# A change to a kernel

A Trainium2 kernel in raw Bass. Each change is traced through the code before it is run; then its result is given, and at the end why.

## The inputs

From the reference program:

~~~python
D_MODEL = 2048
BATCH = 1
SEQ = 256
DEPTH = 2
GRID_W = 64
CTX_LEN = 256
HEAD_DIM = 128
N_Q_HEADS = 8
N_KV_HEADS = 2
Q_PER_KV = N_Q_HEADS // N_KV_HEADS
ATTN_W = N_Q_HEADS * HEAD_DIM
KV_W = N_KV_HEADS * HEAD_DIM
Q_BLOCK = 128
ATTN_SCALE = HEAD_DIM ** -0.5
ROPE_THETA = 10000.0
AXIS_DIM = HEAD_DIM // 2
N_FREQ = AXIS_DIM // 2
CONV_CH = 1024
CONV_WIDTH = 31
CHUNK = 128
SGU_W = D_MODEL
SGU_GROUPS = 8
SGU_GW = SGU_W // SGU_GROUPS
EV_SPLITS = [KV_W, 2 * KV_W, 2 * KV_W + ATTN_W, 2 * KV_W + 2 * ATTN_W,
             2 * KV_W + 2 * ATTN_W + 2 * CONV_CH]
EV_IN = 2 * KV_W + 2 * ATTN_W + 3 * CONV_CH
EV_MIX = ATTN_W + CONV_CH
OD_IN = 3 * SGU_W
N_EVEN = (DEPTH + 1) // 2
N_ODD = DEPTH // 2
EPS = 1e-6
_first_inputs = first_inputs
_narrow_inputs = first_inputs
DEPTH_2 = 1
ATTN_HEADS = 8
ATTN_HEAD_DIM = 128
ATTN_WIDTH = ATTN_HEADS * ATTN_HEAD_DIM
SSM_WIDTH = D_MODEL // 4
SSM_GROUP = 16
SSM_GROUPS = SSM_WIDTH // SSM_GROUP
SSM_STATE = 64
DT_MIN = 1e-3
def setup_inputs(seed=0):
    out = dict(first_inputs(seed))
    for name, value in second_inputs(seed + 1).items():
        if name != "x":
            out[name + "_2"] = value
    return out
def setup_inputs(seed=0):
    import zlib
    import numpy as np
    out = dict(_drawn_inputs(seed))
    spreads = {}
    factors = {'b_ada_2': 8.0,
     'norm1_w_2': 8.0,
     'b_forget_2': 8.0,
     'q_norm_w_2': 8.0,
     'k_norm_w_2': 8.0,
     'ssm_A_re_2': 64.0,
     'ssm_A_im_2': 64.0,
     'ssm_log_dt_2': 64.0,
     'ssm_B_re_2': 64.0,
     'ssm_B_im_2': 64.0,
     'ssm_C_re_2': 64.0,
     'ssm_C_im_2': 64.0,
     'ssm_D_2': 8.0,
     'w_glu_2': 8.0,
     'b_glu_2': 8.0,
     'w_ssm_up_2': 3.148,
     'norm2_w_2': 8.0,
     'w_peer_q_2': 4.836,
     'peer_sub_keys_2': 4.858,
     'peer_u_2': 5.439,
     'peer_v_2': 4.847}
    for name, (base, spread) in spreads.items():
        noise = np.random.default_rng([zlib.crc32(name.encode()), seed]).standard_normal(out[name].shape)
        drawn = base * np.exp(spread * noise) if base else spread * noise
        out[name] = __import__('jax').numpy.asarray(drawn.astype(out[name].dtype))
    for name, factor in factors.items():
        out[name] = (out[name] * factor).astype(out[name].dtype)
    return out
~~~

## The kernel

This version passes the check below. Parts that the changes do not touch are left out, as marked.

~~~python
from contextlib import ExitStack
import concourse.bass as bass
from concourse import mybir
from concourse.alu_op_type import AluOpType as ALU
import numpy as np
F32 = mybir.dt.float32
U32 = mybir.dt.uint32
ACT = mybir.ActivationFunctionType
AX = mybir.AxisListType.X
P = 128
TOK = 256
D = 2048
DT = D // P
EPS = 1e-6
CHUNK = 2048
SLOTS = 4
HEADS = 8
HD = 128
KV = 2
CONV_T = 8
CONV_W = 31
PADW = TOK + CONV_W - 1
SEL = 16
NSLOT = HEADS * SEL
# ... lines 25 to 38 left out
HALF = D // 2
# ... lines 40 to 42 left out
_mid = float(np.floor((2 * np.pi - _hi) * 2.0 ** 20) / 2.0 ** 20)
TURN = (_hi, _mid, 2 * np.pi - _hi - _mid)
HALF_TURN = 3.1415925
LN2 = float(np.log(2.0))
LN2_HI = float(np.floor(LN2 * 2.0 ** 14) / 2.0 ** 14)
# ... lines 48 to 54 stand in the diff
CHUNK0, UNIT0 = {}, {}
_c = _u = 0
for _n, _k, _g in STREAM:
    CHUNK0[_n], UNIT0[_n] = _c, _u
# ... lines 59 to 63 left out
for _n, _k, _g in STREAM:
# ... lines 65 to 80 left out
VEC = {}
# ... lines 82 to 149 left out
def build(nc, xT, ctxT, consts, conds, vecs, weights, first, ada, keysT, wsT, bs, peer_u, v_rows, v_blocks, out):
    x_kept = nc.dram_tensor("x_kept", (P, 2 * D), F32).ap()
    with ExitStack() as ctx:
        def sb(name, shape, dt=F32):
            return ctx.enter_context(nc.sbuf_tensor(name, shape, dt))
        def sem(name):
            return ctx.enter_context(nc.semaphore(name))
# ... lines 157 to 159 left out
        proj = sb("proj", [P, 48, TOK])
        ring = sb("ring", [P, SLOTS, CHUNK])
# ... lines 162 to 164 left out
        sq = sb("sq", [P, DT * TOK])
        att = sb("att", [P, CONV_T * PADW])
# ... lines 167 to 172 left out
        small = sb("small", [P, 192])
# ... lines 174 to 178 left out
        M = ctx.enter_context(nc.psum_tensor("M", [P, 2048], F32))
        G = [ctx.enter_context(nc.psum_tensor(f"G{i}", [P, 512], F32)) for i in range(2)]
        B6 = ctx.enter_context(nc.psum_tensor("B6", [P, 512], F32))
        B7 = ctx.enter_context(nc.psum_tensor("B7", [P, 512], F32))
        O = [B6, B7]
# ... lines 184 to 186 left out
        def V(name):
            a, w = VEC[name]
            return vec[:, a:a + w]
        def mod(name):
            return mods[:, 16 * MOD[name]:16 * MOD[name] + 16]
        def flat(ap):
            return ap.rearrange("p a b -> p (a b)")
        def tiles(ap, n):
            return ap.rearrange("p (n t) -> p n t", n=n)
        def over_tiles(ap, n):
            return ap.unsqueeze(1).to_broadcast([P, n, ap.shape[-1]])
        ident, ones = C("ident"), C("ones")
# ... lines 199 to 210 left out
        eps = small[:, 8:9]
        var2 = att[:, 1536:1792]
        cum, bias_left = att[0:16, 1024:1280], att[0:16, 1280:1536]
        f_min, f_exp_row = att[0:16, 1536:1792], att[0:16, 1792:2048]
# ... lines 215 to 220 stand in the diff
        keys = flat(proj[:, 24:32, :])
        picks = flat(proj[:, 38:39, :]).bitcast(U32)
        gate_w = flat(proj[:, 39:40, :])
        chosen = seeds[:, :, :, :].rearrange("p a b c -> p (a b c)")
# ... lines 225 to 230 left out
        blocks = [sq[:, 0:D], sq[:, D:2 * D], flat(proj[:, 40:48, :])]
# ... lines 232 to 249 left out
        spatial_in, bs_in, keys_in = sem("spatial_in"), sem("bs_in"), sem("keys_in")
        w_in = [sem(f"w_in{s}") for s in range(SLOTS)]
        ada_in = [sem(f"ada_in{s}") for s in range(SLOTS)]
        unit_done, unit_evac = sem("unit_done"), sem("unit_evac")
        ada_used, scale_done, cond_ready = sem("ada_used"), sem("scale_done"), sem("cond_ready")
        first_scaled, first_done, first_evac = sem("first_scaled"), sem("first_done"), sem("first_evac")
        dve_step = sem("dve_step")
        sum_in, sum_done, std_ready = sem("sum_in"), sem("sum_done"), sem("std_ready")
        both_sums, var_in = sem("both_sums"), sem("var_in")
        h_scaled, h_ready, hc_ready = sem("h_scaled"), sem("h_ready"), sem("hc_ready")
        head_sq, head_sums, head_std = sem("head_sq"), sem("head_sums"), sem("head_std")
        head_inv, head_spread, head_used = sem("head_inv"), sem("head_spread"), sem("head_used")
        rot_in, rot_done, qk_ready = sem("rot_in"), sem("rot_done"), sem("qk_ready")
        v_turned, v_ready = sem("v_turned"), sem("v_ready")
# ... lines 264 to 270 stand in the diff
        trig_in, trig_out = sem("trig_in"), sem("trig_out")
        ssm_bc, ssm_bt, ssm_btc = sem("ssm_bc"), sem("ssm_bt"), sem("ssm_btc")
        ssm_bu, ssm_s, ssm_y, ssm_yd, ssm_g = (sem("ssm_bu"), sem("ssm_s"), sem("ssm_y"), sem("ssm_yd"), sem("ssm_g"))
        glu_ready, filled, merged = sem("glu_ready"), sem("filled"), sem("merged")
# ... lines 275 to 283 left out
        row_turned, row_kept, row_dotted, diag_read = (sem("row_turned"), sem("row_kept"), sem("row_dotted"), sem("diag_read"))
        h_kept = sem("h_kept")
        turned, turned_kept = sem("turned"), sem("turned_kept")
        hot_far, hot_near, hot0, hot1 = sem("hot_far"), sem("hot_near"), sem("hot0"), sem("hot1")
# ... lines 288 to 294 stand in the diff
        def _(sp):
            sp.dma_start(cst[:, :], consts).then_inc(consts_in, 16)
            for k in range(4):
                sp.dma_start(flat(x[:, 4 * k:4 * k + 4, :]), xT[:, 4 * k * TOK:4 * (k + 1) * TOK]).then_inc(x_in[k], 16)
            for t in range(DT):
                if t == 1:
                    sp.wait_ge(ada_in[0], 16)
                if t >= SLOTS:
                    sp.wait_ge(unit_done, t - SLOTS + 1)
                sp.dma_start(ring[:, t % SLOTS, 0:FIRST * P], first[t]).then_inc(w_in[t % SLOTS], 16)
            def load(c, slot, units_before):
                if units_before is not None:
                    sp.wait_ge(unit_done, units_before)
                sp.dma_start(ring[:, slot, :], weights[c - DT]).then_inc(w_in[slot], 16)
# ... lines 309 to 334 left out
            for i, (part, tk) in enumerate(((0, 0), (1, 0), (1, 1), (0, 1))):
                sp.wait_ge(out_ready, i + 1)
                sp.dma_start(out[tk * P:(tk + 1) * P, part * HALF:(part + 1) * HALF],
                             x_tok[:, tk * D + part * HALF:tk * D + (part + 1) * HALF]).then_inc(stored, 16)
            sp.wait_ge(stored, 64)
        @block.gpsimd
        def _(pool):
            pool.wait_ge(x_in[0], 16)
            gmask = C("gmask").rearrange("p (j g) -> p j g", j=4).unsqueeze(3).to_broadcast([P, 4, 8, 16])
            def expand(dst, name, q):
                columns = V(name).rearrange("p (a b) -> p a b", a=16)[:, 4 * q:4 * q + 4, :]
                return nc.gpsimd.tensor_tensor(dst.rearrange("p (j g c) -> p j g c", j=4, g=8),
                                               columns.unsqueeze(2).to_broadcast([P, 4, 8, 16]), gmask, ALU.mult)
# ... lines 348 to 354 stand in the diff
                expand(att[:, 512:1024], "B_im", q).then_inc(ssm_bc, 1)
            def expand_c(q):
                if q == 0:
                    pool.wait_ge(h_scaled, 10)
# ... lines 359 to 362 left out
            for n in range(ADA0 + 16 * len(ADA)):
                if n == ADA0 + 16 * 7 + SLOTS:
# ... lines 365 to 367 left out
                if n >= SLOTS:
                    pool.wait_ge(ada_used, n - 2 if 2 * KEPT + SLOTS <= n < 32 + SLOTS and n % 2 == 0 else n - 3)
# ... lines 370 to 372 left out
                pool.dma_start(aring[:, n % SLOTS, :], ada[a]).then_inc(ada_in[n % SLOTS], 16)
            pool.wait_ge(ada_used, ADA0 + 16 * len(ADA))
            for n in range(2 * NSLOT):
# ... lines 376 to 378 left out
                if before is None and n >= EARLY:
                    pool.wait_ge(unit_done, NUNIT - SLOTS + 1 + RING_ROWS.index(ROW_SLOT[n]))
# ... lines 381 to 397 left out
        def _(pe):
            unit_bank = lambda u: G[u % 2]
            def unit(slot, weights_at, k, rhs, u, bank, fresh=None, coming=None):
                order = list(range(k)) if coming is None else [t for _, _, group in coming for t in group]
                starts = {} if coming is None else {group[0]: (signal, value) for signal, value, group in coming}
                for t in order:
                    if fresh is not None:
                        pe.wait_ge(h_ready, 16 * fresh + t + 1)
# ... lines 406 to 409 left out
                mm.then_inc(unit_done, 1)
            def dense(name, rhss, k=DT, first=0, count=None, fresh=None, coming=None):
                per = len(rhss)
                n = dict((a, b) for a, b, _ in STREAM)[name]
                count = n if count is None else count
                c0, u0 = CHUNK0[name] + first, UNIT0[name] + first * per
                def chunk(j, i):
                    c = c0 + j
                    pe.wait_ge(w_in[c % SLOTS], 16 * (c // SLOTS + 1) + 16 * i)
                    for e in range(per):
                        u = u0 + j * per + e
                        if u >= 2:
                            pe.wait_ge(unit_evac, u - 1 + i * SLOTS * per)
                        unit(c % SLOTS, e * k * P if per * k == DT else 0, k, rhss[e], u, unit_bank(u),
                             fresh if j == 0 and e == 0 else None, coming if j == 0 and e == 0 else None)
                whole = count // SLOTS
                if whole >= 2 and u0 >= 2 and (SLOTS * per) % 2 == 0:
                    with pe.Fori(0, whole) as i:
                        for j in range(SLOTS):
                            chunk(j, i)
                    for j in range(whole * SLOTS, count):
                        chunk(j, 0)
                else:
                    for j in range(count):
                        chunk(j, 0)
            sums = [0]
            def feature_sum(src, n, at_a_time=None, bank=B7):
                for t in range(n):
                    if t % (at_a_time or n) == 0:
                        sums[0] += 1
                        pe.wait_ge(sum_in, sums[0])
                    mm = nc.tensor.matmul(bank[:, 0:TOK], lhsT=ones, rhs=src[:, t * TOK:(t + 1) * TOK],
                                          start=(t == 0), stop=(t == n - 1))
                mm.then_inc(sum_done, 1)
            def sum_piece(t, n, added):
                sums[0] += 1
                pe.wait_ge(sum_in, sums[0])
                if n == 4:
                    at = t * TOK if added is sq else t * P
# ... lines 449 to 536 left out
            mm.then_inc(sum_done, 1)
            for t in range(DT):
                pe.wait_ge(w_in[t % SLOTS], 16 * (t // SLOTS + 1))
                pe.wait_ge(h_ready, t + 1)
# ... lines 541 to 545 left out
                mm.then_inc(unit_done, 1)
# ... lines 547 to 552 left out
            mm.then_inc(sum_done, 1)
# ... lines 554 to 574 left out
            def zb(first, count=1):
                dense("zb", [h], first=first - 2, count=count)
            def ez(first, count=1):
                dense("ez", [h], first=first, count=count)
            def ez_and_mean():
                ez(6)
                pe.wait_ge(unit_evac, UNIT0["ez"] + 7)
# ... lines 582 to 585 left out
            def zb_and_variance():
                zb(2)
                pe.wait_ge(unit_evac, UNIT0["ez"] + 9)
                feature_sum(flat(proj[:, 16:24, :]), CONV_T, bank=G[1])
            def zb_after_variance():
                pe.wait_ge(std_ready, 3)
                zb(3)
            attention(0, 4, lambda hh: proj[:, hh, :], lambda hh: kv_keys[:, hh // 4, :],
                      lambda hh, kt: vtok[:, kt * 256 + (hh // 4) * P:kt * 256 + (hh // 4 + 1) * P],
                      sq[:, 2048:3072], False,
                      {0: lambda: ez(4, 2), 1: ez_and_mean, 2: lambda: ez(7), 3: ez_after_mean, 4: zb_and_variance,
                       5: zb_after_variance, 6: lambda: zb(4), 7: lambda: zb(5, 3)})
            dense("ev_out", [proj], first=0, count=4, coming=[(mix_ready, 1, range(0, 14)), (mix_ready, 2, range(14, 16))])
            dense("ev_out", [proj], first=4, count=12)
# ... lines 600 to 618 stand in the diff
                    pe.wait_ge(sgu_read, b - 1)
                for j in range(4):
# ... lines 621 to 652 stand in the diff
            for t in range(DT):
                mm = nc.tensor.matmul(B7[0:16, 0:TOK], lhsT=V("w_f")[:, t * 16:(t + 1) * 16], rhs=h[:, t, :],
                                      start=(t == 0), stop=(t == DT - 1))
            mm.then_inc(f_done, 1)
            def turn_b(q):
# ... lines 658 to 660 left out
                for part in range(2):
# ... lines 662 to 682 left out
            def values_by_token(part, banks):
                u = UNIT0["v2"] + 4 * part
                if part == 0:
                    pe.wait_ge(unit_evac, u)
                for j in range(4):
                    c = CHUNK0["v2"] + 4 * part + j
                    pe.wait_ge(w_in[c % SLOTS], 16 * (c // SLOTS + 1))
# ... lines 690 to 694 left out
                    mm.then_inc(unit_done, 1)
# ... lines 696 to 742 left out
            def turn_to_tokens(src, n):
                b = n % 4
                half = (b % 2) * 1024
# ... lines 746 to 829 left out
            for i in range(PAIRS):
                pe.wait_ge(block_in[i % BSLOTS], 16 * (i // BSLOTS + 1))
                for j in (2 * i, 2 * i + 1):
                    for tk in range(2):
                        for half in range(2):
                            at = (j % 2) * HALF + half * 512
# ... lines 836 to 840 left out
        def _(act):
# ... lines 842 to 844 left out
            def leave_many(u0, tile0, n, func):
                if n >= 8:
                    with act.Fori(0, n // 4) as i:
                        for j in range(4):
                            leave(u0 + j, flat(proj[:, :, :])[:, bass.ds((tile0 + j) * TOK + i * (4 * TOK), TOK)], func, i=4 * i)
                else:
                    for j in range(n):
                        leave(u0 + j, proj[:, tile0 + j, :], func)
# ... lines 853 to 856 left out
            def std(n, count=1, bank=B7):
                sums[0] += count
                act.wait_ge(sum_done, sums[0])
                nc.scalar.activation(rstd[:, :], bank[:, 0:TOK], ACT.Sqrt, bias=eps, scale=1.0 / n).then_inc(std_ready, 1)
            def modulate(nth, shift, after={}):
                for t in range(DT):
# ... lines 863 to 870 left out
                    nc.scalar.activation(h[:, t, :], h[:, t, :], ACT.Identity, bias=shift[:, t:t + 1],
                                         scale=gs[:, t:t + 1]).then_inc(h_ready, 1)
# ... lines 873 to 875 left out
            def head_stds(row=0):
                hn[0] += 1
                act.wait_ge(head_sums, hn[0])
                nc.scalar.activation(head_rows[:, row, :], (B6 if row else M)[0:HEADS, 0:TOK], ACT.Sqrt,
                                     bias=eps[0:HEADS, :], scale=1.0 / HD).then_inc(head_std, 1)
            def softmax_steps(base, nk, pt, scale, between={}):
                w = nk * P
                def exps(hh):
# ... lines 884 to 886 left out
                    for qt in range(2):
                        src = M[:, qt * w:(qt + 1) * w] if nk == 4 else att[:, qt * w:(qt + 1) * w]
                        nc.scalar.activation(att[:, qt * w:(qt + 1) * w], src, ACT.Exp, bias=small[:, 2 + qt:3 + qt],
                                                 scale=scale, accum_out=small[:, 4 + qt:5 + qt]).then_inc(exp_done, 1)
# ... lines 891 to 913 left out
            for e in range(FIRST):
                if e >= FIRST - 2:
                    act.wait_ge(unit_done, DT)
# ... lines 917 to 922 left out
                ins = nc.scalar.activation(dst, first_bank(e), func)
                if e == 1:
                    ins.then_inc(unit_evac, 15)
                elif e == 3:
                    ins.then_inc(unit_evac, 1)
                else:
                    ins.then_inc(first_evac, 1)
            def modulate_ctx(first):
                for t in range(first, first + 8):
                    nc.scalar.activation(hc[:, t, :], hc[:, t, :], ACT.Identity, bias=mod("shift0c")[:, t:t + 1],
                                         scale=small[:, 176 + t:177 + t]).then_inc(hc_ready, 1)
# ... lines 934 to 943 left out
            nc.scalar.activation(cond[:, 1, :], cond[:, 1, :], ACT.Silu).then_inc(cond_ready, 1)
# ... lines 945 to 954 left out
            nc.scalar.activation(sq[:, 3072:4096], M[:, 1024:2048], ACT.Copy).then_inc(v_ready, 1)
            def ez(first, count=1):
                leave_many(UNIT0["ez"] + first, 25 + first, count, ACT.Silu)
            def conv_silu():
                act.wait_ge(conv_normed, 1)
                for t in range(CONV_T):
                    nc.scalar.activation(proj[:, 8 + t, :], proj[:, 8 + t, :], ACT.Silu, bias=V("ln_b")[:, t:t + 1],
                                         scale=V("ln_g")[:, t:t + 1]).then_inc(conv_act, 1)
            def zb(first, count=1):
# ... lines 964 to 967 left out
            def zb_and_conv():
                zb(4)
                conv_silu()
            softmax_steps(0, 4, sq[:, 2048:3072], HD ** -0.5,
                          {0: lambda: ez(4, 2), 1: lambda: ez(6), 2: lambda: ez(7), 3: lambda: ez(8), 4: zb_and_std,
                           5: lambda: zb(3), 6: zb_and_conv, 7: lambda: zb(5, 3)})
            act.dma_start(att[:, 0:1024], wsT).then_inc(spatial_in, 16)
            act.dma_start(att[:, 1024:2048], bs.partition_broadcast(P)).then_inc(bs_in, 16)
            act.wait_ge(ada_used, ADA0 + 16)
            leave_gated(UNIT0["ev_out"], mod("gate0"))
# ... lines 978 to 1001 stand in the diff
            nc.scalar.activation(var2, var2, ACT.Sqrt).then_inc(std_ready, 1)
            modulate(2, mod("shift2"))
            std(D)
            u = UNIT0["w_in"]
            leave_many(u, 0, 4, ACT.Copy)
# ... lines 1007 to 1010 left out
            def copy_b(q):
                act.wait_ge(ssm_bt, q + 1)
                nc.scalar.activation(sq[:, 0:1024].rearrange("p (a b) -> p a b", a=2),
                                     M[:, :].rearrange("p (a b) -> p a b", a=2)[:, :, 0:512], ACT.Copy).then_inc(ssm_btc, 1)
# ... lines 1015 to 1024 left out
            def values_by_token(part, banks):
                act.wait_ge(unit_done, UNIT0["v2"] + 4 * part + 4)
                for tk in range(2):
                    at = 20 + 4 * tk + 2 * part
                    nc.scalar.activation(flat(proj[:, at:at + 2, :]), banks[tk][:, 0:512], ACT.Copy).then_inc(unit_evac, 2)
# ... lines 1030 to 1047 left out
            act.wait_ge(unit_evac, UNIT0["attn_up"])
# ... lines 1049 to 1055 left out
            act.wait_ge(unit_done, UNIT0["gates"])
# ... lines 1057 to 1064 left out
            def keep_scores(r):
                act.wait_ge(sc_done, r + 1)
                for tk in range(2):
                    ins = nc.scalar.activation(scores[tk][:, r * P:(r + 1) * P], O[r % 2][:, tk * P:(tk + 1) * P], ACT.Copy)
                ins.then_inc(sc_copied, 1)
            def to_tokens(dst, n):
                act.wait_ge(ht_done, n + 1)
                b = n % 4
                half = (b % 2) * 1024
# ... lines 1074 to 1096 left out
            def one_hots(g):
# ... lines 1098 to 1100 left out
                for s in range(2):
                    for k in range(4):
                        ins = nc.scalar.activation(both[:, s, k * P:(k + 1) * P], C("iota_keys"), ACT.Abs,
                                                   bias=kept_idx(s, 4 * g + k), scale=-1.0)
# ... lines 1105 to 1107 left out
                nc.scalar.activation(b, b, ACT.Relu, bias=ones[:, 0:1], scale=-1.0).then_inc(hot_near, 1)
                act.wait_ge(hot_near, g + 1)
                for k in range(4):
                    ins = nc.scalar.activation(both[:, 0, k * P:(k + 1) * P], both[:, 0, k * P:(k + 1) * P], ACT.Copy,
                                               scale=kept_coef[:, 4 * g + k:4 * g + k + 1])
                ins.then_inc(hot0, 1)
            def keep_mix(tk, g):
                act.wait_ge(spread, tk * (P // 4) + g + 1)
                nc.scalar.activation(mix[tk][:, :, 4 * g:4 * g + 4, :],
                                     G[g % 2][:, :].rearrange("p (t a j) -> p a t j", t=4, a=P // FREED), ACT.Copy).then_inc(mix_in, 1)
            def keep_row(n):
                k = pe_rows_before(n)
                for half in range(2):
                    act.wait_ge(row_turned, 2 * k + half + 1)
                    if half == 0 and k > 0:
                        act.wait_ge(row_dotted, k)
                    nc.scalar.activation(turned_row[:, half * 1024:(half + 1) * 1024], M[:, half * 1024:(half + 1) * 1024],
                                         ACT.Copy).then_inc(row_kept, 1)
# ... lines 1126 to 1136 left out
            nc.scalar.activation(h_late, h[:, :, P:2 * P], ACT.Copy).then_inc(h_kept, 1)
# ... lines 1138 to 1153 left out
            def weigh_hot(g):
                act.wait_ge(hot_marked, g + 1)
                far = hot[1][:, g % 2, 0, :]
                for k in range(4):
                    n = P + 4 * g + k
                    ins = nc.scalar.activation(far[:, k * P:(k + 1) * P], far[:, k * P:(k + 1) * P], ACT.Copy,
                                               scale=kept_coef[:, n:n + 1])
                ins.then_inc(hot1, 1)
# ... lines 1162 to 1168 left out
        def _(dve):
            V_ = nc.vector
            counts = {}
            def step(ins, on=None):
                s, key = (dve_step, "step") if on is None else (on, on.name)
                counts[key] = counts.get(key, 0) + 1
# ... lines 1175 to 1191 stand in the diff
                step(tt(sq[:, 0:n * TOK] if dst is None else dst, s, s, ALU.mult), on=sum_in)
            def add_tiles(dst, src, n):
                while n > 1:
                    n //= 2
                    step(tt(dst[:, 0:n * TOK], src[:, 0:n * TOK], src[:, n * TOK:2 * n * TOK], ALU.add),
                         on=sum_in if n == 1 else None)
                    src = dst
            def root():
                sums["std"] += 1
                dve.wait_ge(std_ready, sums["std"])
                step(V_.reciprocal(rstd[:, :], rstd[:, :]))
            def scaled(dst3, src3, n):
                step(tt(dst3, src3, over_tiles(rstd[:, :], n), ALU.mult))
            def centre(t3, n, nth, bank=B7):
                dve.wait_ge(sum_done, nth)
                step(V_.scalar_tensor_tensor(out=t3, in0=over_tiles(bank[:, 0:TOK], n), scalar=-1.0 / (n * P), in1=t3,
                                             op0=ALU.mult, op1=ALU.add))
            def ada_tile(n, vector, column, bias):
                dve.wait_ge(ada_in[n % SLOTS], 16 * (n // SLOTS + 1))
                tile = aring[:, n % SLOTS, :]
                V_.tensor_tensor_reduce(out=tile, in0=tile, in1=vector, scale=1.0, scalar=bias, op0=ALU.mult, op1=ALU.add,
                                        accum_out=column).then_inc(ada_used, 1)
            def ada_part(g, first, count):
                for t in range(first, first + count):
                    ada_tile(ADA0 + 16 * g + t, cond[:, 0 if g < 4 else 1, :], mods[:, 64 + 16 * g + t:65 + 16 * g + t],
                             V("ada_b")[:, 32 + 16 * g + t:33 + 16 * g + t])
            def ada_group(g):
                if g == 4:
                    dve.wait_ge(cond_ready, 3)
                ada_part(g, 0, 16)
# ... lines 1222 to 1242 left out
            def softmax(base, nk, scale, finish, between={}, waiting={}):
                w = nk * P
                probs = att[:, 0:2 * w].rearrange("p (a b) -> p a b", a=2)
                def maxima(hh):
                    dve.wait_ge(s_done, base + hh + 1)
                    s = M[:, 0:2 * w].rearrange("p (a b) -> p a b", a=2)
                    if base:
                        if hh:
                            dve.wait_ge(pt_done, base + hh)
# ... lines 1252 to 1270 left out
            S = lambda a: small[:, a:a + 16]
            dt, mag, theta, sin_, cos_, k_, t0, t1 = S(16), S(32), S(48), S(64), S(80), S(96), S(112), S(128)
# ... lines 1273 to 1358 left out
            def first_mods(t):
# ... lines 1360 to 1362 left out
                V_.tensor_tensor_reduce(out=junk, in0=aring[:, 2 * t % SLOTS, :], in1=c_row, scale=1.0,
                                        scalar=V("ada_b")[:, 16 + t:17 + t], op0=ALU.mult, op1=ALU.add,
                                        accum_out=mod("scale0")[:, t:t + 1]).then_inc(scale_done, 1)
                shift, bias = mod("shift0")[:, t:t + 1], V("ada_b")[:, t:t + 1]
# ... lines 1367 to 1420 left out
            ev = UNIT0["ev"]
# ... lines 1422 to 1442 left out
            dve.wait_ge(unit_evac, ev + 12)
# ... lines 1444 to 1447 left out
            dve.wait_ge(conv_step, CONV_T * CONV_W)
            step(head_scale(flat(proj[:, 0:8, :]), 8, V("q_norm")), on=rot_in)
            dve.wait_ge(unit_evac, kv_end)
# ... lines 1451 to 1455 left out
            dve.wait_ge(unit_evac, UNIT0["ez"] + 4)
            def gate_attention(hh, o):
                if hh > 4:
                    dve.wait_ge(unit_evac, UNIT0["ez"] + hh)
                step(tt(proj[:, hh, :], o, proj[:, 24 + hh, :], ALU.mult), on=o_read)
            conv = proj[:, 8:16, :]
            dve.sem_inc(sum_in, 1)
# ... lines 1463 to 1477 left out
            dve.wait_ge(unit_evac, UNIT0["zb"] + 4)
            step(tt(conv[:, 0:6, :], conv[:, 0:6, :], proj[:, 32:38, :], ALU.mult), on=mix_ready)
            dve.wait_ge(unit_evac, UNIT0["zb"] + 6)
            step(tt(conv[:, 6:8, :], conv[:, 6:8, :], proj[:, 38:40, :], ALU.mult), on=mix_ready)
            def add_residual(name, k, added=None):
                t, n = PIECES[k]
                dve.wait_ge(unit_evac, UNIT0[name] + t + n)
# ... lines 1485 to 1498 left out
            ada_part(1, 9, 7)
            ada_part(2, 0, 1)
            add_residual("ev_out", 1)
            ada_part(2, 1, 8)
            add_residual("ev_out", 2)
            ada_part(2, 9, 7)
            add_residual("ev_out", 3)
            add_residual("ev_out", 4)
            mods_from(1)
            mods_from(2)
# ... lines 1509 to 1542 stand in the diff
            mods_from(5)
            step(tt(gs2[:, :], V("final_g"), V("final_g"), ALU.mult))
            norm_weight(gs[:, :], V("norm1_w"), mod("scale2"))
            step(tt(gs[:, :], gs[:, :], V("final_g"), ALU.mult))
            for k in range(len(PIECES)):
# ... lines 1548 to 1554 stand in the diff
            sums["std"] += 1
            dve.wait_ge(std_ready, sums["std"])
            step(V_.reciprocal(var2, var2))
            scaled_into_h(var2)
            root()
# ... lines 1560 to 1599 left out
            dve.wait_ge(unit_evac, wi + 12)
            head_squares(keys_, 8, dst=sq)
            dve.wait_ge(unit_evac, wi + 20)
# ... lines 1603 to 1609 left out
            dve.wait_ge(unit_evac, UNIT0["glu"] + 4)
# ... lines 1611 to 1615 left out
            for t in range(DT):
                V_.scalar_tensor_tensor(out=x[:, t, :], in0=x[:, t, :], scalar=V("final_g")[:, t:t + 1], in1=rstd[:, :],
                                        op0=ALU.mult, op1=ALU.mult).then_inc(x_normed, 1)
# ... lines 1619 to 1622 left out
            part = lambda a, n: flat(proj[:, a:a + n, :])
# ... lines 1624 to 1671 left out
            def name_experts(tk, hh):
# ... lines 1673 to 1685 left out
                at = tk * P + hh * SEL
# ... lines 1687 to 1699 left out
            def pick_part(i):
                n, part = i // 4, i % 4
# ... lines 1702 to 1750 left out
            parts, shares = 4, {}
# ... lines 1752 to 1791 left out
def kernel(**inputs):
# ... lines 1793 to 1797 left out
    def tokens_last(m):
        return np.ascontiguousarray(m.T.reshape(-1, P, TOK).transpose(1, 0, 2)).reshape(P, -1)
    def chunks(w):
        k, n = w.shape
        per = D // k
        t = w.reshape(k // P, P, n // (P * per), per, P).transpose(2, 1, 3, 0, 4)
        return t.reshape(n // (P * per), P, CHUNK)
    ev = a["ev_w_in"][0]
    kv, q, za, ga, gb, zb = np.split(ev, [512, 1536, 2560, 3584, 4608], axis=1)
    u_, v_, z_ = np.split(a["od_w_in"][0], 3, axis=1)
    q2, k2, v2, f2, s2, gs2, ga2 = np.split(a["w_in_2"][0], [1024, 2048, 3072, 3080, 3592, 5640], axis=1)
# ... lines 1809 to 1820 stand in the diff
    def by_output(w, i):
        return w[:, D * i:D * (i + 1)].T.reshape(DT, P, D)
    ada = np.concatenate([np.stack([by_output(a0, 1), by_output(a0, 0)], axis=1).reshape(2 * DT, P, D)]
                         + [by_output(w, i) for w, i in groups])
    biases = np.concatenate([a["ada_b"][0], a["ada_b"][1], a["b_ada_2"][0]])
    vecs = np.zeros((P, NVEC), np.float32)
    def put(name, v):
        at, w = VEC[name]
        vecs[:, at:at + w] = v
    conds = np.ascontiguousarray(np.stack([a["c"].reshape(-1), a["c_ctx"].reshape(-1), a["c_2"].reshape(-1)]))
# ... lines 1831 to 1860 left out
~~~

## The check

Each version is built for the chip and then run in the instruction-level simulator with its race detector on. The run must end, and the outputs must be finite and agree with the reference within bounds. A version can fail by a data race, a semaphore race, a deadlock, NaN or inf, wrong values, a read of memory that it has not written, or a refusal by the build. The simulator fills memory that was never written with NaN and refuses most reads of bytes that still belong to an earlier tile.

## Change 1, to the kernel above

~~~diff
--- before.py
+++ after.py
@@ -48,7 +48,7 @@
 ROUND = 1.5 * 2.0 ** 23
 PIECES = ((0, 4), (4, 4), (8, 4), (12, 3), (15, 1))
 FIRST = 16
-STREAM = [("first", 16, 1), ("ev", 13, 1), ("kv", 4, 1), ("ez", 9, 1), ("zb", 6, 1), ("ev_out", 16, 1), ("od", 48, 1), ("od_out", 16, 1), ("w_in", 20, 1), ("v2", 8, 1),
+STREAM = [("first", 16, 1), ("ev", 13, 1), ("kv", 4, 1), ("ez", 9, 1), ("zb", 6, 1), ("ev_out", 16, 1), ("od", 16, 1), ("wv", 16, 1), ("oz", 16, 1), ("od_out", 16, 1), ("w_in", 20, 1), ("v2", 8, 1),
           ("fill0", 1, 1),
           ("glu", 1, 4), ("fill1", 3, 1), ("up0", 1, 4), ("fill2", 1, 1), ("up1", 1, 4), ("fill3", 1, 1), ("up2", 1, 4),
           ("fill4", 1, 1), ("up3", 1, 4), ("fill5", 1, 1), ("attn_up", 8, 2), ("gates", 24, 1), ("w_out", 16, 1), ("peer_q", 16, 1)]
@@ -215,6 +215,12 @@
         bias_right = lambda hh: sq[0:16, 2560 + TOK * hh:2816 + TOK * hh] if hh < 6 else proj[0:16, 34 + hh, :]
         phases = acc[:, 0, :].rearrange("p (e s n) -> p e s n", e=2, s=16)
         turn_cos, turn_sin = proj[:, 28:32, :], proj[:, 32:36, :]
+        half_sums = [tiles(flat(proj[:, 32 + 4 * i:36 + 4 * i, :]), 8) for i in range(4)]
+        weight_sums = lambda i: [sq[:, (i % 2) * D + 512 * k:(i % 2) * D + 512 * (k + 1)] for k in range(4)]
+        spare_bank = G[1 - UNIT0["oz"] % 2]
+        seven_banks = [M[:, 512 * i:512 * (i + 1)] for i in range(4)] + [B6[:, :], B7[:, :], spare_bank[:, :]]
+        v_tok = [flat(proj[:, 8 * tk:8 * tk + 8, :]) for tk in range(2)]
+        v_sums, v_mean, v_std = small[:, 176:184], small[:, 184:186], small[:, 186:188]
         w_re, w_im, tmp4 = proj[:, 36:40, :], proj[:, 40:44, :], proj[:, 44:48, :]
         z_re, z_im = sq[:, 2048:3072], sq[:, 3072:4096]
         scores = [flat(proj[:, 16:24, :]), flat(proj[:, 40:48, :])]
@@ -264,7 +270,9 @@
         s_done, nmax_ready, exp_done, p_ready = sem("s_done"), sem("nmax_ready"), sem("exp_done"), sem("p_ready")
         pt_done, pt_copied, pv_done, o_read = sem("pt_done"), sem("pt_copied"), sem("pv_done"), sem("o_read")
         conv_normed, conv_act, mix_ready = sem("conv_normed"), sem("conv_act"), sem("mix_ready")
-        gate_v_ready, vt_done, vt_copied = sem("gate_v_ready"), sem("vt_done"), sem("vt_copied")
+        gate_v_ready, halves_made, weights_made = sem("gate_v_ready"), sem("halves_made"), sem("weights_made")
+        wv_done, wv_read, v_block, v_gelu = sem("wv_done"), sem("wv_read"), sem("v_block"), sem("v_gelu")
+        rows_summed, v_var_in, v_std_out = sem("rows_summed"), sem("v_var_in"), sem("v_std_out")
         sgu_done, sgu_read, sgu_ready = sem("sgu_done"), sem("sgu_read"), sem("sgu_ready")
         f_done, f_exp_in, f_exp, f_ln_in, f_ln, bias_ready = (sem("f_done"), sem("f_exp_in"), sem("f_exp"),
                                                              sem("f_ln_in"), sem("f_ln"), sem("bias_ready"))
@@ -288,7 +296,7 @@
         hot_marked = sem("hot_marked")
         spread, mix_in, block_used = sem("spread"), sem("mix_in"), sem("block_used")
         x_stored, x_back = sem("x_stored"), sem("x_back")
-        tile_step, conv_step, x_normed = sem("tile_step"), sem("conv_step"), sem("x_normed")
+        conv_step, x_normed = sem("conv_step"), sem("x_normed")
         out_ready, stored = sem("out_ready"), sem("stored")
         block = ctx.enter_context(nc.Block())
         @block.sync
@@ -348,7 +356,7 @@
             def expand_b(q):
                 if q == 0:
                     pool.wait_ge(tables_ready, 1)
-                    pool.wait_ge(sum_done, 8)
+                    pool.wait_ge(sum_done, 6)
                 else:
                     pool.wait_ge(ssm_bt, q)
                 expand(att[:, 0:512], "B_re", q)
@@ -600,19 +608,38 @@
             residual_sum()
             dense("od", [h], first=0, count=4, fresh=1)
             dense("od", [h], first=4, count=12)
-            dense("od", [h], first=16, count=4)
-            feature_sum(sq, 1)
-            dense("od", [h], first=20, count=12)
-            feature_sum(sq, 1)
-            dense("od", [h], first=32, count=8)
-            def turn_v(b):
-                half = (b % 2) * 1024
-                if b >= 2:
-                    pe.wait_ge(vt_copied, b - 1)
-                for j in range(8):
-                    n, c = (b % 2) * 8 + j, b // 2
-                    mm = nc.tensor.transpose(M[:, half + j * P:half + (j + 1) * P], proj[:, n, c * P:(c + 1) * P], ident)
-                mm.then_inc(vt_done, 1)
+            def values_by_sevens(part):
+                s1, s2, s3, s4 = half_sums
+                for k in range(8):
+                    i = 8 * part + k
+                    c = CHUNK0["wv"] + i
+                    w11, _, w21, w22 = [ring[:, c % SLOTS, 512 * j:512 * (j + 1)] for j in range(4)]
+                    t1, t2, t3, t4 = weight_sums(i)
+                    products = ((h[:, k, 0:P], w11), (h[:, 8 + k, 0:P], w21), (s2[:, k, :], t2), (s3[:, k, :], t3),
+                                (s1[:, k, :], t1), (s4[:, k, :], w22), (h[:, 8 + k, P:2 * P], t4))
+                    pe.wait_ge(w_in[c % SLOTS], 16 * (c // SLOTS + 1))
+                    for n, (tokens, columns) in enumerate(products):
+                        if part == 1 and k == 0:
+                            pe.wait_ge(wv_read, (1, 2, 3, 4, 6, 7, 8)[n])
+                        if n == 2:
+                            pe.wait_ge(weights_made, i + 1)
+                        if i == 0 and n == 2:
+                            pe.wait_ge(halves_made, 4)
+                        if i == 0 and n == 6:
+                            pe.wait_ge(unit_evac, UNIT0["wv"])
+                        mm = nc.tensor.matmul(seven_banks[n], lhsT=tokens, rhs=columns, start=(k == 0), stop=(k == 7))
+                        if k == 7 and n < 6:
+                            mm.then_inc(wv_done, 1)
+                    mm.then_inc(unit_done, 1)
+            values_by_sevens(0)
+            values_by_sevens(1)
+            pe.wait_ge(spatial_in, 16)
+            pe.wait_ge(wv_read, 10)
+            for j in range(2):
+                mm = nc.tensor.matmul(M[:, 512 * j:512 * (j + 1)], lhsT=ones, rhs=att[:, 512 * j:512 * (j + 1)],
+                                      start=True, stop=True)
+            mm.then_inc(rows_summed, 1)
+            dense("oz", [h], first=0, count=4)
             def mix_tokens(b):
                 half = (b % 2) * 1024
                 if b >= 2:
@@ -621,32 +648,24 @@
                     n = 4 * b + j
                     for c in range(2):
                         mm = nc.tensor.matmul(M[:, half + j * TOK + c * P:half + j * TOK + (c + 1) * P],
-                                              lhsT=sq[:, c * D + n * P:c * D + (n + 1) * P],
+                                              lhsT=v_tok[c][:, n * P:(n + 1) * P],
                                               rhs=att[:, (n // 2) * P:(n // 2 + 1) * P], start=True, stop=True)
                 mm.then_inc(sgu_done, 1)
             pe.wait_ge(gate_v_ready, 1)
-            turn_v(0)
-            turn_v(1)
-            dense("od", [h], first=40, count=1)
-            turn_v(2)
-            turn_v(3)
-            dense("od", [h], first=41, count=1)
-            pe.wait_ge(spatial_in, 16)
-            pe.wait_ge(vt_copied, 4)
             mix_tokens(0)
             mix_tokens(1)
-            dense("od", [h], first=42, count=2)
+            dense("oz", [h], first=4, count=2)
             mix_tokens(2)
             mix_tokens(3)
-            dense("od", [h], first=44, count=4)
-            dense("od_out", [proj], first=0, count=6,
+            dense("oz", [h], first=6, count=10)
+            dense("od_out", [proj[:, 16:32, :]], first=0, count=6,
                   coming=[(sgu_ready, b + 1, range(4 * b, 4 * b + 4)) for b in range(4)])
             residual_sums(0)
-            dense("od_out", [proj], first=6, count=4)
+            dense("od_out", [proj[:, 16:32, :]], first=6, count=4)
             residual_sums(1)
-            dense("od_out", [proj], first=10, count=4)
+            dense("od_out", [proj[:, 16:32, :]], first=10, count=4)
             residual_sums(2)
-            dense("od_out", [proj], first=14, count=2)
+            dense("od_out", [proj[:, 16:32, :]], first=14, count=2)
             residual_sums(3)
             residual_sums(4)
             dense("w_in", [h], first=0, count=4, fresh=2)
@@ -978,24 +997,21 @@
             std(D)
             modulate(1, mod("shift1"))
             u = UNIT0["od"]
-            leave_many(u, 0, 8, ACT.Gelu_apprx_tanh)
+            leave_many(u, 16, 8, ACT.Gelu_apprx_tanh)
             act.wait_ge(trig_in, 1)
             nc.scalar.activation(small[:, 64:96], small[:, 64:96], ACT.Sin).then_inc(trig_out, 1)
-            leave_many(u + 8, 8, 8, ACT.Gelu_apprx_tanh)
-            leave_many(u + 16, 16, 16, ACT.Gelu_apprx_tanh)
-            std(D, count=2)
-            leave_many(u + 32, 32, 8, ACT.Silu)
-            def keep_turned(b):
-                act.wait_ge(vt_done, b + 1)
-                half = (b % 2) * 1024
-                nc.scalar.activation(sq[:, (b // 2) * D + half:(b // 2) * D + half + 1024], M[:, half:half + 1024],
-                                     ACT.Copy).then_inc(vt_copied, 1)
-            keep_turned(0)
-            keep_turned(1)
-            leave_many(u + 40, 40, 1, ACT.Silu)
-            keep_turned(2)
-            keep_turned(3)
-            leave_many(u + 41, 41, 7, ACT.Silu)
+            leave_many(u + 8, 24, 8, ACT.Gelu_apprx_tanh)
+            for part in range(2):
+                for n, (tk, half) in enumerate(((0, 0), (1, 1), (0, 1), (1, 0))):
+                    act.wait_ge(v_block, 4 * part + n + 1)
+                    at = 2 * part + half
+                    b = v_tok[tk][:, 512 * at:512 * (at + 1)]
+                    nc.scalar.activation(b, b, ACT.Gelu_apprx_tanh,
+                                         accum_out=v_sums[:, 4 * tk + at:4 * tk + at + 1]).then_inc(v_gelu, 1)
+            leave_many(UNIT0["oz"], 32, 2, ACT.Silu)
+            act.wait_ge(v_var_in, 1)
+            nc.scalar.activation(v_std, v_std, ACT.Sqrt, bias=eps, scale=1.0 / D).then_inc(v_std_out, 1)
+            leave_many(UNIT0["oz"] + 2, 34, 14, ACT.Silu)
             act.wait_ge(ada_used, ADA0 + 64)
             leave_gated(UNIT0["od_out"], mod("gate1"))
             act.wait_ge(var_in, 1)
@@ -1175,17 +1191,6 @@
                 ins.then_inc(s, 1)
                 dve.wait_ge(s, counts[key])
             tt = V_.tensor_tensor
-            loop_count = [0]
-            def affine(buf, n, mul, add=None):
-                base = loop_count[0]
-                loop_count[0] += n
-                with dve.Fori(0, n // 4) as i:
-                    for j in range(4):
-                        t = buf[:, bass.ds(j * TOK + i * (4 * TOK), TOK)]
-                        m = mul[:, bass.ds(4 * i + j, 1)]
-                        a = None if add is None else add[:, bass.ds(4 * i + j, 1)]
-                        V_.tensor_scalar(t, t, m, a, ALU.mult, *([] if add is None else [ALU.add])).then_inc(tile_step, 1)
-                dve.wait_ge(tile_step, base + n)
             sums = {"sum": 0, "std": 0}
             def square_sum(src3, n, dst=None):
                 s = flat(src3)
@@ -1509,34 +1514,99 @@
             normed_into_h(V("norm_g1"), mod("scale1"))
             state_tables()
             dve.sem_inc(tables_ready, 1)
-            od = UNIT0["od"]
-            v = proj[:, 0:16, :]
-            dve.wait_ge(unit_evac, od + 16)
-            add_tiles(sq, flat(v), DT)
-            centre(v, DT, 6)
-            step(tt(sq[:, :], flat(v), flat(v), ALU.mult))
-            add_tiles(sq, sq, DT)
-            ada_group(4)
-            root()
-            scaled(v, v, DT)
-            affine(flat(v), DT, V("od_g"), V("od_b"))
-            dve.sem_inc(gate_v_ready, 1)
+            dve.wait_ge(h_ready, 2 * DT)
+            h11, h12, h21, h22 = h[:, 0:8, 0:P], h[:, 8:16, 0:P], h[:, 0:8, P:2 * P], h[:, 8:16, P:2 * P]
+            s1, s2, s3, s4 = half_sums
+            step(tt(s1, h21, h22, ALU.add), on=halves_made)
+            step(tt(s2, s1, h11, ALU.subtract), on=halves_made)
+            step(tt(s3, h11, h21, ALU.subtract), on=halves_made)
+            step(tt(s4, h12, s2, ALU.subtract), on=halves_made)
+            def sum_weights(i):
+                c = CHUNK0["wv"] + i
+                w11, w12, w21, w22 = [ring[:, c % SLOTS, 512 * j:512 * (j + 1)] for j in range(4)]
+                t1, t2, t3, t4 = weight_sums(i)
+                dve.wait_ge(w_in[c % SLOTS], 16 * (c // SLOTS + 1))
+                if i >= 2:
+                    dve.wait_ge(unit_done, UNIT0["wv"] + i - 1)
+                step(tt(t1, w12, w11, ALU.subtract))
+                step(tt(t2, w22, t1, ALU.subtract))
+                step(tt(t3, w22, w12, ALU.subtract))
+                step(tt(t4, w21, t2, ALU.subtract), on=weights_made)
+            def leave_sevens(part):
+                p1, p2, p6, p7, p5, p3, p4 = seven_banks
+                c11, c12, c21, c22 = [v_tok[tk][:, 1024 * part + 512 * n:1024 * part + 512 * (n + 1)]
+                                      for tk in range(2) for n in range(2)]
+                def free(ins, on=None):
+                    step(ins, on=on)
+                    dve.sem_inc(wv_read, 1)
+                done = lambda n: dve.wait_ge(wv_done, 6 * part + n)
+                done(1)
+                free(V_.tensor_copy(c12, p1))
+                done(2)
+                free(tt(c11, c12, p2, ALU.add), v_block)
+                done(3)
+                free(tt(c12, c12, p6, ALU.add))
+                if part == 1:
+                    dve.sem_inc(unit_evac, 7)
+                done(4)
+                free(tt(c21, c12, p7, ALU.add))
+                done(5)
+                free(tt(c22, c21, p5, ALU.add), v_block)
+                free(tt(c12, c12, p5, ALU.add))
+                done(6)
+                free(tt(c12, c12, p3, ALU.add), v_block)
+                dve.wait_ge(unit_done, UNIT0["wv"] + 8 * part + 8)
+                free(tt(c21, c21, p4, ALU.add), v_block)
+                dve.sem_inc(unit_evac, 1 if part == 1 else 8)
+            dve.wait_ge(cond_ready, 3)
+            for i in range(16):
+                sum_weights(i)
+                if i == 8:
+                    leave_sevens(0)
+                elif i > 1:
+                    ada_part(4, i - 2 if i < 8 else i - 3, 1)
+            leave_sevens(1)
+            dve.wait_ge(bs_in, 16)
+            dve.wait_ge(rows_summed, 1)
+            offsets = tiles(sq[:, 0:2048], DT)
+            for n in range(DT):
+                g = n // 2
+                step(V_.scalar_tensor_tensor(out=offsets[:, n, :], in0=M[:, g * P:(g + 1) * P], scalar=V("od_b")[:, n:n + 1],
+                                             in1=att[:, 1024 + g * P:1024 + (g + 1) * P], op0=ALU.mult, op1=ALU.add))
+            dve.wait_ge(v_gelu, 8)
+            step(V_.tensor_reduce(v_mean, v_sums.rearrange("p (t b) -> p t b", t=2), AX, ALU.add))
+            step(V_.tensor_scalar(v_mean, v_mean, -1.0 / D, None, ALU.mult))
+            for tk in range(2):
+                step(V_.tensor_scalar(v_tok[tk], v_tok[tk], v_mean[:, tk:tk + 1], None, ALU.add))
+            for tk in range(2):
+                step(V_.tensor_tensor_reduce(out=sq[:, D:2 * D], in0=v_tok[tk], in1=v_tok[tk], scale=1.0, scalar=0.0,
+                                             op0=ALU.mult, op1=ALU.add, accum_out=v_std[:, tk:tk + 1]),
+                     on=v_var_in if tk else None)
+            dve.wait_ge(v_std_out, 1)
+            step(V_.reciprocal(v_std, v_std))
+            for tk in range(2):
+                step(V_.tensor_scalar(v_tok[tk], v_tok[tk], v_std[:, tk:tk + 1], None, ALU.mult),
+                     on=gate_v_ready if tk else None)
+            ada_part(4, 13, 3)
             mods_from(3)
-            ada_part(5, 0, 10)
-            dve.wait_ge(bs_in, 16)
+            ada_part(5, 0, 2)
+            two = lambda ap: ap.rearrange("p (c t) -> p c t", c=2)
             for b in range(4):
                 dve.wait_ge(sgu_done, b + 1)
-                for e in range(2):
-                    g = 2 * b + e
-                    lo = (b % 2) * 1024 + e * 512
-                    step(tt(tiles(flat(proj[:, 2 * g:2 * g + 2, :]), 4), tiles(M[:, lo:lo + 512], 4),
-                            over_tiles(att[:, 1024 + g * P:1024 + (g + 1) * P], 4), ALU.add),
-                         on=sgu_read if e else None)
-                t4 = flat(proj[:, 4 * b:4 * b + 4, :])
-                step(tt(t4, t4, flat(proj[:, 16 + 4 * b:20 + 4 * b, :]), ALU.mult))
+                mixed = sq[:, D + (b % 2) * 1024:D + (b % 2 + 1) * 1024]
+                for j in range(4):
+                    n, at = 4 * b + j, (b % 2) * 1024 + j * TOK
+                    step(V_.scalar_tensor_tensor(out=two(mixed[:, j * TOK:(j + 1) * TOK]), in0=two(M[:, at:at + TOK]),
+                                                 scalar=V("od_g")[:, n:n + 1], in1=over_tiles(offsets[:, n, :], 2),
+                                                 op0=ALU.mult, op1=ALU.add), on=sgu_read if j == 3 else None)
+                t4 = flat(proj[:, 16 + 4 * b:20 + 4 * b, :])
+                step(tt(t4, t4, mixed, ALU.mult))
+                if b == 1:
+                    ada_part(5, 2, 4)
+            ada_part(5, 6, 4)
             for b in range(4):
-                dve.wait_ge(unit_evac, od + 36 + 4 * b)
-                t4 = flat(proj[:, 4 * b:4 * b + 4, :])
+                dve.wait_ge(unit_evac, UNIT0["oz"] + 4 + 4 * b)
+                t4 = flat(proj[:, 16 + 4 * b:20 + 4 * b, :])
                 step(tt(t4, t4, flat(proj[:, 32 + 4 * b:36 + 4 * b, :]), ALU.mult), on=sgu_ready)
             ada_part(5, 10, 6)
             mods_from(4)
@@ -1548,7 +1618,7 @@
                 if k < 4:
                     ada_part(6, 4 * k, 4)
                 add_residual("od_out", k, added=att)
-            dve.wait_ge(sum_done, 8)
+            dve.wait_ge(sum_done, 6)
             step(V_.tensor_scalar(var2, B7[:, 0:TOK], EPS / D, EPS * EPS, ALU.mult, ALU.add))
             dve.wait_ge(both_sums, 1)
             step(V_.scalar_tensor_tensor(out=var2, in0=B6[:, 0:TOK], scalar=1.0 / D, in1=var2, op0=ALU.mult, op1=ALU.add), on=var_in)
@@ -1809,12 +1879,14 @@
     early = np.concatenate([kv, ga, gb[:, :4 * P]], axis=1)
     first = early.reshape(DT, P, FIRST * P)
     up = a["w_ssm_up_2"][0]
-    parts = [gb[:, 4 * P:], q, za[:, :P], kv, za[:, P:], zb[:, :2 * P], zb[:, 2 * P:], a["ev_w_out"][0], v_, u_, z_, a["od_w_out"][0], s2, k2, q2, v2, ga2[:, 12 * P:13 * P], a["w_glu_2"][0], ga2[:, 13 * P:], up[:, :4 * P],
+    parts = [gb[:, 4 * P:], q, za[:, :P], kv, za[:, P:], zb[:, :2 * P], zb[:, 2 * P:], a["ev_w_out"][0], u_, v_, z_, a["od_w_out"][0], s2, k2, q2, v2, ga2[:, 12 * P:13 * P], a["w_glu_2"][0], ga2[:, 13 * P:], up[:, :4 * P],
              ga2[:, 4 * P:5 * P], up[:, 4 * P:8 * P], ga2[:, 5 * P:6 * P], up[:, 8 * P:12 * P], ga2[:, 6 * P:7 * P], up[:, 12 * P:],
              ga2[:, 7 * P:8 * P], a["w_attn_up_2"][0], gs2, ga2[:, :4 * P], ga2[:, 8 * P:12 * P], a["w_out_2"][0], a["w_peer_q_2"][0]]
     def tall_chunks(w):
         return w.reshape(4, 4, P, -1, 512).transpose(3, 0, 2, 1, 4).reshape(-1, P, CHUNK)
-    weights = np.concatenate([tall_chunks(w) if w is v2 else chunks(w) for w in parts])
+    def quartered_chunks(w):
+        return w.reshape(2, 8, P, 2, 2, 512).transpose(3, 1, 2, 0, 4, 5).reshape(-1, P, CHUNK)
+    weights = np.concatenate([tall_chunks(w) if w is v2 else (quartered_chunks(w) if w is v_ else chunks(w)) for w in parts])
     assert len(weights) == NCHUNK - DT
     a0, a1, a2 = a["ada_w"][0], a["ada_w"][1], a["w_ada_2"][0]
     groups = [(a0, 2), (a1, 0), (a1, 1), (a1, 2)] + [(a2, i) for i in range(6)]
~~~

### Trace

1. Hunks in order.
 - STREAM splits `od` 48 into `od` 16, `wv` 16, `oz` 16.
 - New views: `half_sums` (proj 32:48), `weight_sums` (sq halves), `seven_banks` (M's four banks, B6, B7, spare G), `v_tok` (proj 0:16), and `v_sums`, `v_mean`, `v_std` (small 176:188).
 - New semaphores replace `vt_done` and `vt_copied`; `tile_step` goes.
 - The Pool wait on `sum_done` goes from 8 to 6.
 - PE: seven products per chunk, `rows_summed`, `oz` pieces, `od_out` from proj 16:32.
 - ACT: gelu for u in tiles 16:32, gelu with sums on v, `leave_many` pieces of 2 and 14 for `oz`.
 - DVE: sums of halves, weight sums, combining, norm over tokens, offsets, gating.
 - Host: order u, v, z and `quartered_chunks`.

2. Numbers. 16+13+4+9+6+16 = 64, so od starts at chunk and unit 64, wv at 80, oz at 96, od_out at 112. All entries up to there have g = 1. `spare_bank = G[1 - 96 % 2]` is G[1].

3. Is the seven-product algebra right? `reshape(2, 8, P, 2, 2, 512).transpose(3, 1, 2, 0, 4, 5)` gives chunk 8*part+k, with columns ordered row half, then column half, which matches w11, w12, w21, w22. With t4 = w21 - t2, `c21 + p4` carries the right sign. c11 = p1+p2, c12 = p1+p6+p5+p3, c22 = p1+p6+p7+p5. The bank order p1, p2, p6, p7, p5, p3, p4 equals the order in `products`. The values agree.

4. Are the seven banks free at i = 0? B7 was last read by `std(D)`, which precedes h_ready. G[1] held unit 79, and `pe.wait_ge(unit_evac, UNIT0["wv"])` waits for 80. In part 1 the waits (1,2,3,4,6,7,8) match the reads: p5 is read twice, at counts 5 and 6. Each product has its own bank, so one group's start flag clears no other group's bits, as the Trainium skill's "PSUM — Partial Sum Buffer" describes for a 2 KiB region.

5. Can a weight sum be overwritten early? At i = 2 DVE waits for unit_done 81, which is chunk 0. At i = 8 it waits for 87, chunk 6. At i = 15 it waits for 94, chunk 13. The ring slot of chunk i is freed by that chunk's unit_done, which follows weights_made i+1. DVE's reads come first.

6. Does the i = 8 exchange lock up? DVE makes the sums of chunk 8, then runs `leave_sevens(0)`. That needs wv_done 6 and unit_done 88, both from chunk 7. PE at chunk 8 waits on wv_read 1 to 8, which DVE is then posting. It moves on.

7. ACT's gelu order (0,0), (1,1), (0,1), (1,0) follows v_block: c11, c22, c12, c21. DVE reads none of those blocks again inside `leave_sevens` after its v_block increment. `accum_out` fills all eight columns before `dve.wait_ge(v_gelu, 8)`.

8. The removed sums: two `feature_sum(sq, 1)` calls, two sum_in increments (the `add_tiles` endings), `std(D, count=2)` and one `root()` go together. The absolute waits fall from 8 to 6. These balance among the printed lines.

9. The ada tiles: i = 2..7 give 0..5 and i = 9..15 give 6..12. Then come 13..15; group 5 is 2+4+4+6 = 16. All are used in order.

10. `rows_summed` writes M banks 0 and 1 after wv_read 10, which covers p1 and p2 of part 1. att 0:1024 is guarded by `spatial_in`. offsets = rowsum*od_b + bs, and the mix is scaled by od_g: the same function as before. sq 0:2048 is free, since `leave_sevens(1)` waited for unit_done 96.

11. unit_evac through wv: 80 + 8 + 7 + 1 = 96. Unit 96 waits for 95 and writes G[0]. Unit 97 waits for 96 and writes G[1], which p4 held. Could ACT's increment for unit 96 supply that 96 in place of DVE's last `sem_inc`? ACT has passed v_block 8 by then, and that increment comes from the instruction that reads p4, so the bytes are safe. The two increments themselves are not ordered, because DVE's last `sem_inc` follows v_block 8. This remains a possible semaphore complaint.

12. The oz evacuation on ACT: `leave_many(UNIT0["oz"], 32, 2, ACT.Silu)` has n = 2, takes the plain branch and leaves units 96 and 97, giving unit_evac 98. Then comes `leave_many(UNIT0["oz"] + 2, 34, 14, ACT.Silu)`. With n = 14 the function takes `if n >= 8`, and `act.Fori(0, n // 4)` runs 14 // 4 = 3 trips of four.
 - Trip 0: units 98..101, tiles 34..37.
 - Trip 1: units 102..105.
 - Trip 2: units 106..109, tiles 42..45.
 The `else` belongs to n < 8, so units 110 and 111 (tiles 46, 47) have no printed evacuation. unit_evac stops at 98 + 12 = 110.

13. Did earlier calls meet this? The printed looped calls of the old code had n = 8 or 16, and the 7-unit call took the plain branch. A count of 14 is the first printed looped one that four does not divide. Lines 853 to 856 are left out; they follow the `else` body and precede `std`. `leave_gated` has no printed definition and has to fit near there, and nothing printed adds a remainder.

14. Following 110 forward:
 - PE unit 110 waits for 109 and unit 111 waits for 110, so both run.
 - `dense("od_out", ..., first=0, count=6)` has whole = 1, so it takes the plain loop, and unit 112 waits for unit_evac 111. This is never reached.
 - ACT goes to `leave_gated(UNIT0["od_out"], mod("gate1"))`, which needs unit 112 done. That never comes.
 - DVE at b = 3 waits for unit_evac 96 + 4 + 12 = 112. It halts there.
 - At b = 0..2 it needed 100, 104 and 108, which were reached.
 Each of the three engines waits on another.

15. Everything before that stop moves. ACT waits for v_var_in after unit 97. DVE reaches it with rows_summed and v_gelu 8, and neither needs unit 98. `mix_tokens(2)` waits for sgu_read 1, which DVE posts at b = 0.

16. Weighing. The stop at unit_evac 110 holds on every schedule, from the printed `leave_many`. The unordered increments of step 11 come earlier in time but harm no data, and might be reported or not. The remaining doubt is an unseen remainder line. The forecast is a deadlock of PE, ACT and DVE at the end of oz.

Verdict before the run: it deadlocks (chance of passing: 6 in 100).

### Result

The version failed with a semaphore race.

~~~text
SemaphoreRace: Activation (I-10236) increments semaphore 127:unit_evac from 96 to 97 and is not ordered after PE (I-4462)'s wait for it >= 96, which can be met by DVE (I-13557) (incremented it to 96) and also by this update: on hardware the wait may pass after either.
~~~

## Trying a fix

Step 11 found it: PE's wait for 96 is unit 97's, DVE's update to 96 is the last `sem_inc` of `leave_sevens(1)`, and Activation's 96 to 97 leaves unit 96. Activation must first wait for 96. Step 12's unprocessed units 110 and 111 need a second cure.

~~~diff
--- before.py
+++ after.py
@@ -1009,8 +1009,10 @@
                     nc.scalar.activation(b, b, ACT.Gelu_apprx_tanh,
                                          accum_out=v_sums[:, 4 * tk + at:4 * tk + at + 1]).then_inc(v_gelu, 1)
+            act.wait_ge(unit_evac, UNIT0["oz"])
             leave_many(UNIT0["oz"], 32, 2, ACT.Silu)
             act.wait_ge(v_var_in, 1)
             nc.scalar.activation(v_std, v_std, ACT.Sqrt, bias=eps, scale=1.0 / D).then_inc(v_std_out, 1)
-            leave_many(UNIT0["oz"] + 2, 34, 14, ACT.Silu)
+            leave_many(UNIT0["oz"] + 2, 34, 12, ACT.Silu)
+            leave_many(UNIT0["oz"] + 14, 46, 2, ACT.Silu)
             act.wait_ge(ada_used, ADA0 + 64)
             leave_gated(UNIT0["od_out"], mod("gate1"))
~~~

The new wait orders every Activation increment from 97 on after the DVE increments that PE's wait counts. DVE reaches 96 after unit_done 96 without needing Activation, so no cycle forms. Twelve units fill three trips and two take the plain branch, so unit_evac reaches 112. The split holds even if a left-out line handles remainders. What remains is a fault in later or unprinted code that the first stop hid. Chance of passing: 84 in 100.

The patched version passed the check.

The pass confirms that the patched version is clean in the check; it was not run on a chip. The wait cures the race for the check. It gives up Activation leaving unit 96 before DVE's last `sem_inc`. No run tested the 12 and 2 split alone. "without needing Activation" is too wide: PE's wait for 80 needs Activation's earlier increments, all before the new wait. `leave_many` as printed still drops a remainder when n is 8 or more. That reading rests on left-out lines 853 to 856 adding none, and no run confirmed it.

## Why change 1 failed

The rule that decides the case: an increment that a wait did not count, but that could also meet it in place of one that it counted, must be ordered after the wait, or after the increments that the wait counted. It is one of the settled points of the check's tools. Before the change ACT alone evacuated the 48 units of `od`, so `unit_evac` rose there in one engine's order.

The second fault is read from the printed code and was not shown by a run, since the failing run stopped before it. A loop of n // 4 trips of four leaves n % 4 units without an increment, so, unless a remainder loop follows, a count that takes the looped branch must be a multiple of four or be split.

By the code, a chip's data looks safe. ACT's increment follows `v_block` 8, attached to the instruction that reads `p4`. The Trainium skill's "PSUM — Partial Sum Buffer" says engine-attached updates fire on completion, so G[1] is already read whichever increment meets the wait.

On a chip. Only the checker objects to this; by the code and the pages no harm to the result on a chip follows (not run).

The trace in hindsight. Step 11 found this pair: "The two increments themselves are not ordered". It then called it only "a possible semaphore complaint", and step 16 said it "might be reported or not". The assumption was that safe bytes weaken the fault. The check lists a semaphore race separately from a data race, and in the failing version no printed wait on ACT, before it evacuates unit 96, follows DVE's last `sem_inc` (the wait for `v_var_in` comes only after units 96 and 97), so the pair was open on any schedule. It is also met at unit 97, well before the stop at `unit_evac` 110 that step 16 ranked first.

The second fault, steps 12 to 14, stands by the printed `leave_many`: 14 // 4 gives 3 trips, 12 units. The failing version was not run that far. The patched version does not have it, since it splits the call into 12 and 2.

To carry over. When a second engine takes over part of a counting semaphore, look at each wait that the previous engine's increments are meant to meet. Every increment by the next engine that such a wait does not count, but that could also meet it in place of one that it counts, must be ordered after that wait, or after the increments that the wait counts; an order after the read alone is not enough. If neither order holds for such an increment, forecast a semaphore race even where the data is safe.
